# A change to a kernel

A Trainium2 kernel in raw Bass. Each change is traced through the code before it is run; then its result is given, and at the end why.

## The inputs

From the reference program:

~~~python
D_MODEL = 1024
BATCH = 1
SEQ = 1024
DEPTH = 1
GRID_W = 64
CTX_LEN = 256
D_RWKV = 512
D_CONV = 512
RWKV_HEAD = 64
RWKV_HEADS = D_RWKV // RWKV_HEAD
CONV_WIDTH = 3
LORA_W = 64
LORA_A = 64
LORA_G = 128
N_EXPERTS = 16
EC_CAPACITY = 2
D_EXPERT = 1024
NORM_EPS = 1e-6
GN_EPS = 64e-5
RWKV_COLS = 3 * D_RWKV + LORA_W + LORA_A + LORA_G
CONV_COLS = 3 * D_CONV
D_IN = RWKV_COLS + CONV_COLS
HEAD_DIM = 64
A_HEADS = D_MODEL // (2 * HEAD_DIM)
A_KV_HEADS = max(1, A_HEADS // 4)
A_WINDOW = 128
B_HEADS = D_MODEL // (2 * HEAD_DIM)
B_PATTERNS = ((128, 1), (512, 4), (2048, 16))
BLOCK = 128
ROPE_THETA = 10000.0
EPS = 1e-6
NEG = -1e30
A_WIDTH = A_HEADS * HEAD_DIM
A_KV_WIDTH = A_KV_HEADS * HEAD_DIM
B_WIDTH = B_HEADS * HEAD_DIM
MIX_WIDTH = A_WIDTH + B_WIDTH
IN_SPLITS = (A_WIDTH, A_KV_WIDTH, A_KV_WIDTH, A_WIDTH, B_WIDTH, B_WIDTH, B_WIDTH, B_WIDTH)
IN_WIDTH = sum(IN_SPLITS)
_drawn_inputs = setup_inputs
def setup_inputs(seed=0):
    out = dict(first_inputs(seed))
    for name, value in second_inputs(seed + 1).items():
        if name != "x":
            out[name + "_2"] = value
    return out
def setup_inputs(seed=0):
    import zlib
    import numpy as np
    out = dict(_drawn_inputs(seed))
    spreads = {}
    factors = {'c_ctx': 3.86,
     'norm1_g': 5.147,
     'norm2_g': 8.0,
     'w_lora_up': 22.987,
     'a0': 2.817,
     'k_k': 24.163,
     'k_a': 5.674,
     'gn_g': 64.0,
     'gn_b': 64.0,
     'final_g': 2.77,
     'norm_gain_2': 3.054,
     'q_norm_a_2': 8.0,
     'k_norm_a_2': 8.0,
     'sinks_a_2': 200.0,
     'q_norm_b_2': 8.0,
     'k_norm_b_2': 8.0}
    for name, (base, spread) in spreads.items():
        noise = np.random.default_rng([zlib.crc32(name.encode()), seed]).standard_normal(out[name].shape)
        drawn = base * np.exp(spread * noise) if base else spread * noise
        out[name] = __import__('jax').numpy.asarray(drawn.astype(out[name].dtype))
    for name, factor in factors.items():
        out[name] = (out[name] * factor).astype(out[name].dtype)
    return out
~~~

## The kernel

This version passes the check below. Parts that the changes do not touch are left out, as marked.

~~~python
from contextlib import ExitStack
import numpy as np
import concourse.bass as bass
from concourse import mybir
F32 = mybir.dt.float32
F32R = mybir.dt.float32r
U32 = mybir.dt.uint32
ALU = mybir.AluOpType
ACT = mybir.ActivationFunctionType
AX = mybir.AxisListType.X
P = 128
D = 1024
KT = D // P
T = 1024
TT = T // P
# ... lines 16 to 34 left out
def _constants():
# ... lines 36 to 53 left out
    parts["eps"] = np.full((P, 1), EPS)
# ... lines 55 to 91 left out
class Chain:
    def __init__(self, eng, sem):
        self.eng, self.sem, self.n = eng, sem, 0
    def __call__(self, ins):
        self.n += 1
        ins.then_inc(self.sem, 1)
        self.eng.wait_ge(self.sem, self.n)
# ... lines 99 to 112 left out
def sems(nc, signals, *names):
    return [signals.new(n) for n in names]
def ring_sems(nc, signals, name, n):
    return [signals.new(f"{name}{i}") for i in range(n)]
def phase_project(nc, g, ctx0):
    NB = 4
    NX = TA // P
    WR, SR, RR, MR = 2, 3, 4, 2
# ... lines 121 to 135 left out
    with ExitStack() as ctx:
# ... lines 137 to 145 left out
        rs = sb(nc, ctx, "x_rs", [P, NX])
        w = sb(nc, ctx, "w_in_ring", [P, WR, KT, P])
        with ExitStack() as early:
            more = sb(nc, early, "x_more", [P, 5, D])
        wh = sb(nc, ctx, "w_in_hi", [P, SR, KT, P], F32R)
        wl = sb(nc, ctx, "w_in_lo", [P, SR, KT, P], F32R)
# ... lines 152 to 164 left out
        loaded, rows_t, cols, sig_ok, cond_ok = sems(nc, ctx0, "par_loaded", "par_turned", "par_cols", "par_sig", "par_cond")
        ada_in = ring_sems(nc, ctx0, "ada_in", NB)
        parts_ok, part_ok, summed, modded = sems(nc, ctx0, "ada_parts", "ada_part_taken", "ada_summed", "ada_done")
        x_in = ring_sems(nc, ctx0, "pj_x_in", NX)
        w_l = ring_sems(nc, ctx0, "pj_w_in", WR)
        stored = ring_sems(nc, ctx0, "pj_stored", 3)
        (sumsq, scaled, turned, put_v, put_a, ready, prod, copied, mixed, ksq_ok, khead, kk_ok, chain_v,
         khread, kcopied, rooted, kroot, h_hi, h_lo, w_hi, w_lo, vturned, vcopied) = sems(nc, ctx0, "pj_sumsq", "pj_scaled", "pj_turned", "pj_put_v", "pj_put_a", "pj_ready", "pj_prod",
# ... lines 173 to 185 left out
        def _(sp):
            def load_w(n):
                kind, j = order[n]
                if n >= WR:
                    sp.wait_ge(w_lo, n - WR + 1)
                at = column(kind, j)
                sp.dma_start(w[:, n % WR, :, :], win[:, :, at:at + P]).then_inc(w_l[n % WR], 16)
# ... lines 193 to 202 left out
            for b in range(NB):
                if b == NB - 1:
                    for n in range(WR):
                        load_w(n)
                sp.dma_start(ada[:, b, :, :], adaw[:, :, b * 512:(b + 1) * 512]).then_inc(ada_in[b], 16)
            for n in range(WR, NT):
# ... lines 209 to 229 left out
        def split_w(act, n):
            act.wait_ge(w_l[n % WR], 16 * (n // WR + 1))
# ... lines 232 to 235 left out
            act.activation(wh[:, n % SR, :, :], w[:, n % WR, :, :], ACT.Copy).then_inc(w_hi, 1)
        @block.scalar
        def _(act):
# ... lines 239 to 257 left out
            for i in range(NX):
# ... lines 259 to 261 left out
                act.activation(rs[:, i:i + 1], ss[:, i:i + 1], ACT.Sqrt, scale=1.0 / D, bias=g.c("eps")).then_inc(rooted, 1)
# ... lines 263 to 265 left out
            for b in range(NB):
                if b == NB - 1:
                    for n in range(WR):
# ... lines 269 to 278 left out
            for n in range(WR, SR):
# ... lines 280 to 287 left out
            for n in range(NT):
# ... lines 289 to 301 left out
                if n in HEADS:
                    for q, (lo, hi) in enumerate(THIRDS):
                        act.wait_ge(khread, 3 * HEADS.index(n) + q + 1)
                        act.activation(ksq[:, lo:hi], ksq[:, lo:hi], ACT.Sqrt).then_inc(kroot, 1)
# ... lines 306 to 312 left out
        def _(dve):
            step = Chain(dve, chain_v)
            def split_lo(n):
                dve.wait_ge(w_hi, n + 1)
                if n == 0:
                    dve.wait_ge(turned, NX)
                dve.tensor_tensor(wl[:, n % SR, :, :], w[:, n % WR, :, :], wh[:, n % SR, :, :], ALU.subtract).then_inc(w_lo, 1)
# ... lines 320 to 343 left out
            for i in range(NX):
                dve.wait_ge(rooted, i + 1)
                step(dve.reciprocal(rs[:, i:i + 1], rs[:, i:i + 1]))
                dve.tensor_scalar(xin[i], xin[i], rs[:, i:i + 1], None, ALU.mult).then_inc(scaled, 1)
# ... lines 348 to 350 left out
            for b in range(NB):
                if b == NB - 1:
                    for n in range(WR):
# ... lines 354 to 359 left out
            for k in range(KT):
# ... lines 361 to 365 left out
                dve.tensor_tensor(hTl[:, k, :], xT[:, k, :], hTh[:, k, :], ALU.subtract).then_inc(h_lo, 1)
            for n in range(WR, SR):
# ... lines 368 to 426 left out
        def _(pe):
# ... lines 428 to 475 left out
            for n in range(NT):
                kind, j = order[n]
                pe.wait_ge(w_lo, n + 1)
# ... lines 479 to 481 left out
                parts = ((wl, hTh), (wh, hTl), (wh, hTh))
# ... lines 483 to 506 left out
def phase_wkv(nc, g, ctx0):
# ... lines 508 to 531 left out
    with ExitStack() as ctx:
# ... lines 533 to 573 left out
        up_in, zeroed, tanh_ok, halved, fade_done, chain_v, chain_a, chain_p = sems(
# ... lines 575 to 667 left out
        def _(act):
            act.activation(g.lora[0:64, :], g.lora[0:64, :], ACT.Tanh).then_inc(tanh_ok, 1)
            step = Chain(act, chain_a)
# ... lines 671 to 761 left out
        def _(dve):
# ... lines 763 to 814 left out
            def sums(s):
# ... lines 816 to 819 left out
                dve.tensor_tensor(v.x[0:C], v.pi[0:C], v.sw[0:C], ALU.subtract)
                n = mark(dve.tensor_tensor(v.x[C:P], over_tokens(v.pi[C:P, :, C - 1]), v.pi[C:P], ALU.subtract))
# ... lines 822 to 1047 left out
def phase_heads_out(nc, g, ctx0, blocks):
# ... lines 1049 to 1059 left out
    with ExitStack() as ctx:
# ... lines 1061 to 1074 left out
        multiplied, taken_part, summed, taken, row_in = sems(
            nc, ctx0, "ada_multiplied", "ada_part_taken2", "ada_summed2", "ada_taken_second", "ada_row_in")
        adaw = g.i["ada_w"].rearrange("l (k p) n -> p (l k) n", p=P)
        loaded, chain_v = sems(nc, ctx0, "ho_loaded", "ho_chain")
# ... lines 1079 to 1081 left out
        lora_ok, xg_ok, picked, a_read, kk_ok, squared, inverted, raised, rks_ok, shifted = sems(
# ... lines 1083 to 1087 left out
        def freed(eng, kind, i):
            eng.wait_ge(free[bank(kind, i)], seq[kind, i] // NBANK + 1)
# ... lines 1090 to 1202 left out
        def _(act):
# ... lines 1204 to 1234 left out
            act.activation(std[:, :], g.ps[bank("var", 0)][0:C, :], ACT.Sqrt, scale=1.0 / HD, bias=g.c("gn_eps")[0:C]).then_inc(free[bank("var", 0)], 1)
# ... lines 1236 to 1320 left out
def phase_mix_out(nc, g, ctx0):
    with ExitStack() as ctx:
        wraw, g1, w_in = g.wraw, g.g1, g.w_out_in
        wh = sb(nc, ctx, "w_out_hi", [P, KT, D], F32R)
        wl = sb(nc, ctx, "w_out_lo", [P, KT, D], F32R)
# ... lines 1326 to 1331 left out
        rs = sb(nc, ctx, "x1_rs", [P, TT])
# ... lines 1333 to 1337 left out
        w_hi, w_lo, m_hi, m_lo, rw_in, chain_v, chain_a = sems(
# ... lines 1339 to 1342 left out
        prod, x1_ok, sumsq, xn_ok, turned, h2_ok, logit, ex_ok, shifted, aff_ok, aff_t = sems(
# ... lines 1344 to 1355 left out
        def _(sp):
            sp.dma_start(rw[:, :, :], g.i["router_w"].rearrange("l (k p) n -> p (l k) n", p=P)).then_inc(rw_in, 16)
            for k in range(3, KT):
                sp.wait_ge(w_lo, k - 2)
# ... lines 1360 to 1371 left out
        def _(pool):
            for t in range(TT):
# ... lines 1374 to 1376 left out
                pool.tensor_tensor(ml[:, t % 2, 0:4, :], g.yT[:, :, t * P:(t + 1) * P], mh[:, t % 2, 0:4, :], ALU.subtract)
                pool.tensor_tensor(ml[:, t % 2, 4:8, :], g.bT[:, :, t * P:(t + 1) * P], mh[:, t % 2, 4:8, :], ALU.subtract).then_inc(m_lo, 1)
        @block.tensor
        def _(pe):
# ... lines 1381 to 1395 left out
            for t in range(TT):
# ... lines 1397 to 1399 left out
                for k in range(KT):
                    if t == 0:
                        pe.wait_ge(w_lo, k + 1)
                    for p, (lhs, rhs) in enumerate(((ml, wh), (mh, wl), (mh, wh))):
# ... lines 1404 to 1421 left out
        def _(act):
# ... lines 1423 to 1428 left out
            for k in range(KT):
# ... lines 1430 to 1432 left out
                act.activation(wh[:, k, :], wraw[:, k % 3, :], ACT.Copy).then_inc(w_hi, 1)
            for t in range(TT):
                act.wait_ge(x1_ok, t + 1)
                act.activation(sq[:, :], x1[:, t % 2, :], ACT.Square, accum_out=ss[:, t:t + 1]).then_inc(chain_a, 1)
                act.wait_ge(chain_a, t + 1)
                act.activation(rs[:, t:t + 1], ss[:, t:t + 1], ACT.Sqrt, scale=1.0 / D, bias=g.c("eps")).then_inc(sumsq, 1)
# ... lines 1439 to 1450 left out
        def _(dve):
            step = Chain(dve, chain_v)
            for k in range(KT):
                dve.wait_ge(w_hi, k + 1)
                dve.tensor_tensor(wl[:, k, :], wraw[:, k % 3, :], wh[:, k, :], ALU.subtract).then_inc(w_lo, 1)
            step(dve.tensor_scalar(g.a2[:, :], g.mod[:, 32:40, 0], 1.0, None, ALU.add))
            step(dve.tensor_tensor(g.a2[:, :], g.a2[:, :], g.p("norm2_g"), ALU.mult))
            for t in range(TT):
# ... lines 1459 to 1471 left out
                step(dve.reciprocal(rs[:, t:t + 1], rs[:, t:t + 1]))
                dve.tensor_scalar(xn[:, t % 2, :], x1[:, t % 2, :], rs[:, t:t + 1], None, ALU.mult).then_inc(xn_ok, 1)
# ... lines 1474 to 1478 left out
            dve.tensor_tensor(aff[:, :, :], lg, wide(mx[:, :]), ALU.subtract).then_inc(shifted, 1)
# ... lines 1480 to 1487 left out
def phase_experts(nc, g, ctx0):
    RING, RH = 6, 6
    PARTS = 4
    PART = KT // PARTS
# ... lines 1492 to 1498 left out
    with ExitStack() as ctx:
        w = sb(nc, ctx, "exp_w", [P, RING, PART, D])
        wl = sb(nc, ctx, "exp_w_lo", [P, RH, PART, D], F32R)
        wh = sb(nc, ctx, "exp_w_hi", [P, RH, PART, D], F32R)
# ... lines 1503 to 1519 left out
        (w_read, hi_ok, lo_ok, xs_t, xs_put, xs_hi, xs_ok, sig, gs, hid_ok, hid_t, hid_hi, hidT_ok, o_ok, added, top, top_t, later, flipped, picked, chain_v) = sems(
# ... lines 1521 to 1539 left out
        def _(pool):
# ... lines 1541 to 1544 left out
            for n in range(RH):
                pool.wait_ge(hi_ok, n + 1)
                pool.tensor_tensor(wl[:, n, :, :], w[:, n, :, :], wh[:, n, :, :], ALU.subtract).then_inc(lo_ok, 1)
# ... lines 1548 to 1560 left out
        def _(pe):
# ... lines 1562 to 1577 left out
            def product(kind, e, bank, lhs_hi, lhs_lo):
                for h in range(PARTS):
                    n = place[kind, e, h]
                    pe.wait_ge(lo_ok, n + 1)
                    for k in range(PART):
                        kk = h * PART + k
                        for p, (lhs, wide) in enumerate(((lhs_lo, wh[:, n % RH]), (lhs_hi, wl[:, n % RH]), (lhs_hi, wh[:, n % RH]))):
# ... lines 1585 to 1614 left out
        def _(act):
            def split(n):
                act.wait_ge(w_in[n % RING], 16 * (n // RING + 1))
                if n >= RH:
                    act.wait_ge(w_read, n - RH + 1)
                for k in range(PART):
                    last = act.activation(wh[:, n % RH, k, :], w[:, n % RING, k, :], ACT.Copy)
                last.then_inc(hi_ok, 1)
# ... lines 1623 to 1630 left out
            for n in range(RH):
                split(n)
            put_xs(0)
            for n in range(1, len(loads) + 1):
# ... lines 1635 to 1649 left out
                if n + RH - 1 < len(loads):
                    split(n + RH - 1)
        @block.vector
        def _(dve):
            step = Chain(dve, chain_v)
            def split(n):
                dve.wait_ge(hi_ok, n + 1)
                if n >= RH:
                    dve.wait_ge(w_read, n - RH + 1)
                dve.tensor_tensor(wl[:, n % RH, :, :], w[:, n % RING, :, :], wh[:, n % RH, :, :], ALU.subtract).then_inc(lo_ok, 1)
            def split_xs(e):
                dve.wait_ge(xs_hi, e + 1)
                dve.tensor_tensor(xsl[:, :, :], xsT[:, :, :], xsh[:, :, :], ALU.subtract).then_inc(xs_ok, 1)
            def split_hid(e):
                dve.wait_ge(hid_hi, e + 1)
                for q in range(2):
                    last = dve.tensor_tensor(hidl[:, 4 * q:4 * q + 4, :].rearrange("p k t -> p (k t)"), g.ps[q][:, :],
                                             hidh[:, 4 * q:4 * q + 4, :].rearrange("p k t -> p (k t)"), ALU.subtract)
# ... lines 1668 to 1678 left out
            dve.wait_ge(flipped, 1)
            value, index = g.ps[6][:, 0:NE], g.ps[6][:, NE:2 * NE]
            dve.tensor_tensor(taken[:, :], halves[:, 0, 0], value, ALU.is_ge)
            step(dve.scalar_tensor_tensor(offset[:, :], halves[:, 0, 1], -float(T // 2), index, ALU.add, ALU.subtract))
            dve.tensor_tensor(g.valsT[:, :], halves[:, 0, 0], value, ALU.max)
            step(dve.tensor_tensor(offset[:, :], offset[:, :], taken[:, :], ALU.mult))
            step(dve.scalar_tensor_tensor(offset[:, :], index, float(T // 2), offset[:, :], ALU.add, ALU.add))
            dve.tensor_copy(g.idxT[:, :], offset[:, :]).then_inc(picked, 1)
            split_xs(0)
            dve.wait_ge(lo_ok, RH)
            for n in range(1, len(loads) + 1):
                kind, e = tasks.get(n, ("", 0))
                if kind == "gate":
                    for q in range(2):
                        s = slice(q * 512, (q + 1) * 512)
                        dve.wait_ge(sig, 2 * e + q + 1)
                        if e >= 1:
                            dve.wait_ge(hid_t, e)
                        dve.tensor_tensor(hid[:, s], sg[:, s], g.ps[2 + q][:, :], ALU.mult).then_inc(gs, 1)
                if kind == "up":
                    dve.wait_ge(gs, 2 * e + 2)
                    dve.wait_ge(w_read, n)
                    for q in range(2):
                        s = slice(q * 512, (q + 1) * 512)
                        last = dve.tensor_tensor(hid[:, s], hid[:, s], g.ps[4 + q][:, :], ALU.mult)
                    last.then_inc(hid_ok, 1)
                    if e + 1 < NE:
                        split_xs(e + 1)
                if kind == "down":
                    dve.wait_ge(w_read, n)
                    if e >= 2:
                        dve.wait_ge(added, 16 * (e - 1))
                    for q in range(2):
                        s = slice(q * 512, (q + 1) * 512)
                        last = dve.scalar_tensor_tensor(o[:, e % 2, s], g.ps[6 + q][:, :], g.valsT[:, e:e + 1], g.g2[:, s], ALU.mult, ALU.mult)
                    last.then_inc(o_ok, 1)
                turned = 0 if (kind, e) == ("up", 0) else e + 1 if kind == "down" and e + 1 < NE else -1
                if turned >= 0:
                    split_hid(turned)
                if n + RH - 1 < len(loads):
                    split(n + RH - 1)
BLOCKS = [(0, 512, "qa"), (512, 256, "kva"), (768, 512, "ga"), (1280, 512, "qb"), (1792, 512, "kb"), (2816, 512, "gb"),
          (2304, 512, "vb")]
AH, AKV, BH = 8, 2, 8
def phase_second_project(nc, g, ctx0):
    NB = len(BLOCKS)
    HT = TT // 2
    tiles = [(n, half * HT + t) for half in range(2) for n in range(NB) for t in range(HT)]
    pieces = [(half * NB + n, k) for half in range(2) for n in range(NB) for k in range(KT)]
    WR, SR = 4, 14
    AT = {HT: 2 * HT, HT + 1: 2 * HT + 2, HT + 2: 5 * HT, HT + 3: 5 * HT + 2}
    LATER = {m: t for t, m in AT.items()}
    with ExitStack() as ctx:
        hTh = sb(nc, ctx, "h3_hi", [P, HT, KT, P], F32R)
        hTl = sb(nc, ctx, "h3_lo", [P, HT, KT, P], F32R)
        wh = sb(nc, ctx, "w2_hi", [P, SR, 512], F32R)
        wl = sb(nc, ctx, "w2_lo", [P, SR, 512], F32R)
        hss = sb(nc, ctx, "h_ss", [P, 8])
        hrs = sb(nc, ctx, "h_rs", [P, 8])
        A, B = (g.mixT[:, 4 * i:4 * i + 4, :].rearrange("p t n -> p (t n)") for i in range(2))
        w = A[:, 0:WR * 512].rearrange("p (r n) -> p r n", r=WR)
        gt = A[:, WR * 512:(WR + 2) * 512].rearrange("p (r n) -> p r n", r=2)
        ng = A[:, (WR + 2) * 512:(WR + 4) * 512].rearrange("p (a n) -> p a n", a=2)
        free = slice(T // 2, T)
        x = [g.qaT[:, 0:2, free], g.qaT[:, 2:4, free], g.qbT[:, 0:2, free], g.qbT[:, 2:4, free]]
        xn = [g.kbT[:, 0:2, free], g.kbT[:, 2:4, free]]
        fg = g.kaT[:, 0:2, free]
        turns = sb(nc, ctx, "gain_by_rope", [P, HT, 2, HD])
        ss = sb(nc, ctx, "cb_ss", [P, 2, TT])
        rs = sb(nc, ctx, "cb_rs", [P, 2, TT])
        rope = B[:, 0:1024].rearrange("p (t q c) -> p t q c", t=TT, q=4)
        gains = B[:, 1024:1280].rearrange("p (i d) -> p i d", d=HD)
        sq = B[:, 1280:1792]
        qn = B[:, 1792:2816].rearrange("p (r n) -> p r n", r=2)
        qr = B[:, 2816:3840].rearrange("p (r n) -> p r n", r=2)
        h_in = ring_sems(nc, ctx0, "sp_h_in", HT)
        x_in = ring_sems(nc, ctx0, "cb_x_in", HT)
        x_later = ring_sems(nc, ctx0, "cb_x_later_in", HT)
        x2_out = ring_sems(nc, ctx0, "cb_x2_stored", HT)
        rows_in, h_out, rooted, ok, rooted2, scaled, turned, h_hi, h_lo, chain_a = sems(
# ... lines 1759 to 1765 stand in the diff
        block = ctx.enter_context(nc.Block())
        x_v = g.moe.rearrange("(t p) (a n) -> t p a n", p=P, a=2)
        x2_v = g.x2_rows.rearrange("t p (a n) -> t p a n", a=2)
        def parts_of(t):
            return (hTh[:, t], hTl[:, t]) if t < HT else (g.hh[:, :, :], g.hl[:, :, :])
        ROT = ("qa", "kva", "qb", "kb")
        rots = [(n, t) for n, t in tiles if BLOCKS[n][2] in ROT]
        rot_no = {x: i for i, x in enumerate(rots)}
        gates = [(n, t) for n, t in tiles if BLOCKS[n][2] in ("ga", "gb")]
        gate_no = {x: i for i, x in enumerate(gates)}
# ... lines 1776 to 1781 stand in the diff
                if k < KT - 1:
                    eng.wait_ge(released, (KT - 1) * blk + k + 1)
                else:
                    eng.wait_ge(prod, HT * (blk + 1))
        @block.sync
        def _(sp):
            sp.dma_start(x[0], x_v[0]).then_inc(x_in[0], 16)
            for q, (blk, k) in enumerate(pieces):
# ... lines 1790 to 1796 stand in the diff
                    sp.dma_start(rope[:, :, :, :], g.i["rope"].rearrange("p (t q c) -> p t q c", t=TT, q=4)).then_inc(tab_in, 16)
                    for i, name in enumerate(("q_norm_a_2", "k_norm_a_2", "q_norm_b_2", "k_norm_b_2")):
                        sp.dma_start(gains[:, i, :], g.i[name].to_broadcast([P, HD])).then_inc(gain_in, 16)
        @block.gpsimd
        def _(pool):
            def load_h(t):
                pool.wait_ge(h_out, 32 * (t - HT + 1))
                pool.wait_ge(prod, HT * (NB - 1) + t - HT + 1)
                for part, dst in ((0, hTh), (1, hTl)):
                    pool.dma_start(dst[:, t % HT, :, :].rearrange("p k t -> p (k t)"), g.h3[part, t - HT]).then_inc(h_in[t % HT], 16)
            def store_x2(t):
                pool.wait_ge(ok, t + 1)
                pool.dma_start(x2_v[t], x[t % HT]).then_inc(x2_out[t % HT], 16)
            def load_x(t):
                pool.wait_ge(x2_out[t % HT], 16)
                pool.wait_ge(scaled, t - HT + 1)
                pool.dma_start(x[t % HT], x_v[t]).then_inc(x_later[t % HT], 16)
            def store_h(t):
                pool.wait_ge(h_lo, t + 1)
# ... lines 1816 to 1821 stand in the diff
                if blk == 1 and k < HT:
                    store_x2(k)
                if blk == 1 and k >= HT:
                    load_x(k)
                for t, m in AT.items():
                    at = KT * (m // HT + 1) + 2 * (m % HT)
                    if q == at + 2:
                        store_x2(t)
                    if q == at + 5:
                        store_h(t)
                if blk == NB and k in (2, 5):
                    load_h(HT + k // 3)
                if blk == NB and k == KT - 1:
                    load_h(HT + 2)
                    load_h(HT + 3)
        @block.tensor
        def _(pe):
            def turn(i):
                n, t = rots[i]
                pe.wait_ge(rot, i + 1)
                if i >= 2:
                    pe.wait_ge(rput, i - 1)
                bank = g.ps[4 + i % 2]
                for k in range(4 if BLOCKS[n][2] != "kva" else 2):
                    mm = pe.transpose(bank[:, k * P:(k + 1) * P], qr[:, i % 2, k * P:(k + 1) * P], g.c("ident"))
                mm.then_inc(rturned, 1)
            def turn_rows(t):
                pe.wait_ge(scaled, t + 1)
                if t >= 1:
                    pe.wait_ge(h_lo, t)
                v = xn[t % 2].rearrange("p a (k n) -> p a k n", n=P)
                for k in range(KT):
                    mm = pe.transpose(g.ps[6 + k // 4][:, (k % 4) * P:(k % 4 + 1) * P], v[:, k // 4, k % 4], g.c("ident"))
                mm.then_inc(turned, 1)
            turn_rows(0)
            for m, (n, t) in enumerate(tiles):
                blk, cols = m // HT, BLOCKS[n][1]
                if m < HT:
                    pe.wait_ge(h_lo, t + 1)
                    if t + 1 < HT:
                        turn_rows(t + 1)
                elif n == 0:
                    pe.wait_ge(h_in[t % HT], 32)
                if m >= 4:
                    pe.wait_ge(taken, m - 3)
# ... lines 1867 to 1873 stand in the diff
                            f = t % HT
                            mm = pe.matmul(g.ps[m % 4][:, :], rhs[:, q % SR, f * P:(f + 1) * P], lhs[:, :, k, :], **at)
                        else:
                            mm = pe.matmul(g.ps[m % 4][:, 0:cols], lhs[:, t % HT, k, :], rhs[:, q % SR, 0:cols], **at)
                    if t % HT == HT - 1 and k < KT - 1:
                        mm.then_inc(released, 1)
                mm.then_inc(prod, 1)
                if m >= 2 and tiles[m - 2] in rot_no:
                    turn(rot_no[tiles[m - 2]])
                if m - 1 in LATER:
                    turn_rows(LATER[m - 1])
        @block.scalar
        def _(act):
            def split(q):
                act.wait_ge(w_in[q % WR], 16 * (q // WR + 1))
                wait_slot(act, q)
                act.activation(wh[:, q % SR, 0:width(q)], w[:, q % WR, 0:width(q)], ACT.Copy).then_inc(w_hi, 1)
            def store_gate(i):
                n, t = gates[i]
                act.wait_ge(taken, tiles.index((n, t)) + 1)
                half = t // HT
                act.dma_start(g.gates[t % HT + (0 if BLOCKS[n][2] == "ga" else 4)][:, half * 512:(half + 1) * 512],
                              gt[:, i % 2, :]).then_inc(g.gates_out[i % 2], 16)
            def root(t, j):
                act.wait_ge(ok, t + 1) if j else act.wait_ge((x_in if t < HT else x_later)[t % HT], 16)
                if not j and t >= 2:
                    act.wait_ge(turned, t - 1)
                act.activation(xn[t % 2], x[t % HT], ACT.Square, accum_out=ss[:, j, t:t + 1]).then_inc(chain_a, 1)
                root.n += 1
                act.wait_ge(chain_a, root.n)
                act.activation(rs[:, j, t:t + 1], ss[:, j, t:t + 1], ACT.Sqrt, scale=1.0 / D, bias=g.c("eps")).then_inc(rooted2 if j else rooted, 1)
            def high(t):
                act.wait_ge(turned, t + 1)
                if t > HT:
                    act.wait_ge(h_out, 32 * (t - HT))
                for i in range(2):
                    last = act.activation(parts_of(t)[0][:, 4 * i:4 * i + 4, :], g.ps[6 + i][:, :].rearrange("p (k t) -> p k t", t=P), ACT.Copy)
                last.then_inc(h_hi, 1)
            def store(i):
                n, t = rots[i]
                kind = BLOCKS[n][2]
                act.wait_ge(rturned, i + 1)
# ... lines 1916 to 1934 stand in the diff
                act.wait_ge(prod, m + 1)
                if kind in gain_of:
                    i = rot_no[n, t]
                    wide = 128 if kind == "kva" else 512
                    if i >= 1:
                        act.wait_ge(hsum, i)
                    act.activation(sq[:, 0:wide], bank[:, 0:wide], ACT.Square).then_inc(squared, 1)
                    act.wait_ge(hsum, i + 1)
                    act.activation(hrs[:, 0:wide // HD], hss[:, 0:wide // HD], ACT.Sqrt, scale=1.0 / HD, bias=g.c("eps")).then_inc(hroot, 1)
                elif kind in ("ga", "gb"):
                    i = gate_no[n, t]
                    if i >= 2:
                        act.wait_ge(g.gates_out[i % 2], 16 * (i // 2))
                    act.activation(gt[:, i % 2, :], bank[:, :], ACT.Sigmoid).then_inc(sig_ok, 1)
                if m >= 1 and tiles[m - 1] in gate_no:
                    store_gate(gate_no[tiles[m - 1]])
                if m == HT * NB:
                    for i in range(HT):
                        act.wait_ge(x2_out[i], 32)
                if m >= 2 and tiles[m - 2] in rot_no:
                    store(rot_no[tiles[m - 2]])
                if m - 2 in LATER:
                    high(LATER[m - 2])
                if m in LATER:
                    root(LATER[m], 0)
                    root(LATER[m], 1)
                for k in {0: (0, 1, 2), 1: (3, 4, 5), 2: (6, 7), 3: ()}[m % HT]:
                    if m // HT + 1 < 2 * NB:
                        split(KT * (m // HT + 1) + k)
            for r in range(2):
                act.wait_ge(g.gates_out[r], 16 * len(gates) // 2)
        @block.vector
        def _(dve):
            step = Chain(dve, chain_v)
            def final_norm(t):
                dve.wait_ge(rooted, t + 1)
                step(dve.reciprocal(rs[:, 0, t:t + 1], rs[:, 0, t:t + 1]))
                dve.scalar_tensor_tensor(x[t % HT], x[t % HT], rs[:, 0, t:t + 1], fg, ALU.mult, ALU.mult).then_inc(ok, 1)
            def second_norm(t):
                dve.wait_ge(rooted2, t + 1)
                step(dve.reciprocal(rs[:, 1, t:t + 1], rs[:, 1, t:t + 1]))
                dve.scalar_tensor_tensor(xn[t % 2], x[t % HT], rs[:, 1, t:t + 1], ng, ALU.mult, ALU.mult).then_inc(scaled, 1)
            def low(t):
                dve.wait_ge(h_hi, t + 1)
                for i in range(2):
# ... lines 1980 to 1993 stand in the diff
            dve.wait_ge(tab_in, 16)
            for m, (n, t) in enumerate(tiles):
                kind, bank = BLOCKS[n][2], g.ps[m % 4]
                if m == HT * NB:
                    for i in range(HT):
                        dve.wait_ge(x2_out[i], 32)
                    dve.wait_ge(h_out, 32 * HT)
                if kind in gain_of:
                    i = rot_no[n, t]
                    nh = 2 if kind == "kva" else 8
                    wide = nh * HD
                    dve.wait_ge(squared, i + 1)
                    dve.tensor_reduce(hss[:, 0:nh], sq[:, 0:wide].rearrange("p (h d) -> p h d", d=HD), AX, ALU.add).then_inc(hsum, 1)
                    dve.wait_ge(hroot, i + 1)
                    step(dve.reciprocal(hrs[:, 0:nh], hrs[:, 0:nh]))
                    if kind == "kva":
                        dve.tensor_copy(g.va[:, t, :], bank[:, 128:256])
                    q = qn[:, i % 2, 0:wide].rearrange("p (h d) -> p h d", d=HD)
                    if t % HT == 0:
                        step(dve.tensor_tensor(turns[:, :, :, :].rearrange("p t a d -> p (t a) d"),
                                               rope[:, t:t + HT, :, :].rearrange("p t (a b) c -> p (t a) (b c)", a=2),
                                               gains[:, gain_of[kind], :].unsqueeze(1).to_broadcast([P, 2 * HT, HD]), ALU.mult))
                    dve.tensor_tensor(q, bank[:, 0:wide].rearrange("p (h d) -> p h d", d=HD),
                                      hrs[:, 0:nh].unsqueeze(2).to_broadcast([P, nh, HD]), ALU.mult).then_inc(taken, 1)
                    dve.wait_ge(taken, m + 1)
                    if kind == "kva":
                        twice = qr[:, i % 2, 0:2 * wide].rearrange("p (h c d) -> p h c d", c=2, d=HD)
                        o = twice[:, :, 0]
                    else:
                        o = qr[:, i % 2, :].rearrange("p (h d) -> p h d", d=HD)
                    cos, sin = (turns[:, t % HT, a, :].unsqueeze(1).to_broadcast([P, nh, HD]) for a in range(2))
                    if i >= 2:
                        dve.wait_ge(rturned, i - 1)
                    dve.tensor_tensor(o, q, cos, ALU.mult)
                    step(dve.tensor_tensor(q, q, sin, ALU.mult))
                    half = HD // 2
                    for h in range(2):
                        last = dve.tensor_tensor(o[:, :, h * half:(h + 1) * half], o[:, :, h * half:(h + 1) * half],
                                                 q[:, :, (1 - h) * half:(2 - h) * half], ALU.add)
                    if kind == "kva":
                        step(last)
                        last = dve.tensor_copy(twice[:, :, 1], o)
                    last.then_inc(rot, 1)
                elif kind == "vb":
                    dve.wait_ge(prod, m + 1)
                    dve.tensor_copy(g.vb[:, t, :], bank[:, :]).then_inc(taken, 1)
                else:
                    i = gate_no[n, t]
                    dve.wait_ge(sig_ok, i + 1)
                    dve.tensor_tensor(gt[:, i % 2, :], gt[:, i % 2, :], bank[:, :], ALU.mult).then_inc(taken, 1)
                if m - 2 in LATER:
                    low(LATER[m - 2])
                if m in LATER:
                    final_norm(LATER[m])
                    second_norm(LATER[m])
def phase_second_attend(nc, g, ctx0):
    pairs = [(0, hp, t) for hp in range(AH // 2) for t in range(TT)] + [(1, hp, t) for t in range(TT) for hp in range(BH // 2)]
    NPAIR = len(pairs)
    with ExitStack() as ctx:
        bias = sb(nc, ctx, "bias_sb", [P, T + 2 * P])
        sinks = sb(nc, ctx, "sinks_sb", [P, AH])
        nsink = sb(nc, ctx, "sinks_neg", [P, AH])
        sa = sb(nc, ctx, "scores_a", [P, 2, AH, 2 * P + 1])
        s = sb(nc, ctx, "scores", [P, 4, T])
        pr = sb(nc, ctx, "probs", [P, 4, T + 1])
        pT = sb(nc, ctx, "probsT", [P, 4, KT, P])
        m = sb(nc, ctx, "row_max", [P, 4, 2])
        l = sb(nc, ctx, "row_sum", [P, 8])
        (loaded, sunk, qk, part, maxed, exped, pturned, pcopied_v, pcopied_a, pv, chain_v, out_ok, normed) = sems(
            nc, ctx0, "at_loaded", "at_sunk", "at_scores", "at_part", "at_max", "at_exp", "at_turned", "at_copied_v", "at_copied_a",
            "at_pv", "at_chain", "at_out", "at_normed")
        gates_in = ring_sems(nc, ctx0, "at_gates_in", KT)
        block = ctx.enter_context(nc.Block())
        def keys(i):
            b, hp, t = pairs[i // 2]
            lo = 0 if b else max(0, t - 1)
            return lo, t + 1 - lo
        def parts(i):
            n = keys(i)[1] * P
            return [(c, min(n, c + 512)) for c in range(0, n, 512)]
# ... lines 2074 to 2077 left out
        def split(i):
            n = keys(i)[1]
            return n if not pairs[i // 2][0] else min(4, n) if n > 4 else 0
# ... lines 2081 to 2135 left out
        def _(act):
# ... lines 2137 to 2146 left out
            def copy(i):
                n, c = keys(i)[1], split(i)
# ... lines 2149 to 2163 left out
        def _(dve):
# ... lines 2165 to 2189 left out
            def put(i):
                n, c = keys(i)[1], split(i)
# ... lines 2192 to 2222 left out
def phase_second_out(nc, g, ctx0):
    with ExitStack() as ctx:
        wh = sb(nc, ctx, "w_out2_hi", [P, KT, D], F32R)
        wl = sb(nc, ctx, "w_out2_lo", [P, KT, D], F32R)
# ... lines 2227 to 2232 left out
        w_hi, w_lo, m_hi, m_lo, prod, ok = sems(
# ... lines 2234 to 2237 left out
        def _(sp):
            for k in range(3, KT):
                sp.wait_ge(w_lo, k - 2)
# ... lines 2241 to 2255 left out
        def _(pe):
            for t in range(TT):
# ... lines 2258 to 2260 left out
                for k in range(KT):
                    if t == 0:
                        pe.wait_ge(w_lo, k + 1)
                    for p, (lhs, rhs) in enumerate(((ml, wh), (mh, wl), (mh, wh))):
# ... lines 2265 to 2269 left out
        def _(pool):
            for t in range(TT):
# ... lines 2272 to 2274 left out
                pool.tensor_tensor(ml[:, t % 2, :, :], g.mixT[:, :, t * P:(t + 1) * P], mh[:, t % 2, :, :], ALU.subtract).then_inc(m_lo, 1)
        @block.scalar
        def _(act):
            def split(t):
                if t >= 2:
                    act.wait_ge(prod, t - 1)
                act.activation(mh[:, t % 2, :, :], g.mixT[:, :, t * P:(t + 1) * P], ACT.Copy).then_inc(m_hi, 1)
            split(0)
            for k in range(KT):
                if k == 3:
                    split(1)
                act.wait_ge(w_in[k % 3], 16 * (k // 3 + 1))
                act.activation(wh[:, k, :], wraw[:, k % 3, :], ACT.Copy).then_inc(w_hi, 1)
            for t in range(2, TT):
                split(t)
        @block.vector
        def _(dve):
            for k in range(KT):
                dve.wait_ge(w_hi, k + 1)
                dve.tensor_tensor(wl[:, k, :], wraw[:, k % 3, :], wh[:, k, :], ALU.subtract).then_inc(w_lo, 1)
# ... lines 2295 to 2352 left out
        def c(name):
            at, n = CONST_AT[name]
            return g.const[:, at:at + n]
# ... lines 2356 to 2405 left out
~~~

## The check

Each version is built for the chip and then run in the instruction-level simulator with its race detector on. The run must end, and the outputs must be finite and agree with the reference within bounds. A version can fail by a data race, a semaphore race, a deadlock, NaN or inf, wrong values, a read of memory that it has not written, or a refusal by the build. The simulator fills memory that was never written with NaN and refuses most reads of bytes that still belong to an earlier tile.

## Change 1, to the kernel above

~~~diff
--- before.py
+++ after.py
@@ -1759,7 +1759,7 @@
             nc, ctx0, "cb_rows_in", "cb_h_stored", "cb_rooted", "cb_x2", "cb_rooted2", "cb_scaled", "cb_turned", "cb_h_hi",
             "cb_h_lo", "cb_chain_a")
         w_in = ring_sems(nc, ctx0, "sp_w_in", WR)
-        w_hi, w_lo, released = sems(nc, ctx0, "sp_w_hi", "sp_w_lo", "sp_w_read")
+        w_hi, w_lo, w_lo_first, released = sems(nc, ctx0, "sp_w_hi", "sp_w_lo", "sp_w_lo_first", "sp_w_read")
         (tab_in, gain_in, prod, squared, hroot, hsum, taken, rot, rturned, rput, chain_v, sig_ok) = sems(
             nc, ctx0, "sp_tab_in", "sp_gain_in", "sp_prod", "sp_squared", "sp_hroot", "sp_hsum", "sp_taken", "sp_rot",
             "sp_rturned", "sp_rput", "sp_chain", "sp_sig")
@@ -1776,6 +1776,11 @@
         gain_of = {"qa": 0, "kva": 1, "qb": 2, "kb": 3}
         def width(q):
             return BLOCKS[pieces[q][0] % NB][1]
+        def wait_lo(eng, q):
+            if q < KT and q % 2:
+                eng.wait_ge(w_lo_first, q // 2 + 1)
+            else:
+                eng.wait_ge(w_lo, q // 2 + 1 if q < KT else q - KT // 2 + 1)
         def wait_slot(eng, q):
             if q >= SR:
                 blk, k = pieces[q - SR]
@@ -1790,7 +1795,7 @@
                 if 1 <= q < HT:
                     sp.dma_start(x[q], x_v[q]).then_inc(x_in[q], 16)
                 if q >= WR:
-                    sp.wait_ge(w_lo, q - WR + 1)
+                    wait_lo(sp, q - WR)
                 at = BLOCKS[blk % NB][0]
                 sp.dma_start(w[:, q % WR, 0:width(q)], g.i["w_in_2"][0, k * P:(k + 1) * P, at:at + width(q)]).then_inc(w_in[q % WR], 16)
                 if q == WR - 1:
@@ -1816,6 +1821,8 @@
                 for part, src in ((0, g.hh), (1, g.hl)):
                     pool.dma_start(g.h3[part, t - HT], src[:, :, :].bitcast(F32).rearrange("p k t -> p (k t)")).then_inc(h_out, 16)
             for q, (blk, k) in enumerate(pieces):
+                if q < KT and q % 2:
+                    continue
                 pool.wait_ge(w_hi, q + 1)
                 wait_slot(pool, q)
                 pool.tensor_tensor(wl[:, q % SR, 0:width(q)], w[:, q % WR, 0:width(q)], wh[:, q % SR, 0:width(q)], ALU.subtract).then_inc(w_lo, 1)
@@ -1867,7 +1874,7 @@
                 for k in range(KT):
                     q = KT * blk + k
                     if t % HT == 0:
-                        pe.wait_ge(w_lo, q + 1)
+                        wait_lo(pe, q)
                     for p, (lhs, rhs) in enumerate(((hTl, wh), (hTh, wl), (hTh, wh))):
                         at = dict(start=(k == 0 and p == 0), stop=(k == KT - 1 and p == 2))
                         if BLOCKS[n][2] in ("ga", "gb"):
@@ -1916,19 +1923,30 @@
                 k = 2 if kind == "kva" else 4
                 dst = {"qa": g.qaT, "kva": g.kaT, "qb": g.qbT, "kb": g.kbT}[kind]
                 act.activation(dst[:, :, t * P:(t + 1) * P], g.ps[4 + i % 2][:, 0:k * P].rearrange("p (k t) -> p k t", k=k), ACT.Copy).then_inc(rput, 1)
-            root.n = 0
+            root.n = 1
             act.dma_start(fg, g.i["final_g"].rearrange("(b a n) -> b a n", b=1, a=2).to_broadcast([P, 2, 512])).then_inc(rows_in, 16)
             act.dma_start(ng, g.i["norm_gain_2"].rearrange("b (a n) -> b a n", a=2).to_broadcast([P, 2, 512])).then_inc(rows_in, 16)
-            for i in range(HT + 2):
-                if i < HT:
-                    root(i, 0)
-                if 1 <= i < HT + 1:
-                    root(i - 1, 1)
-                if i < 4:
-                    split(2 * i)
-                    split(2 * i + 1)
-                if i >= 2:
-                    high(i - 2)
+            act.activation(rs[:, 0, 0:1], g.c("eps"), ACT.Sqrt).then_inc(chain_a, 1)
+            split(0)
+            root(0, 0)
+            split(1)
+            root(0, 1)
+            root(1, 0)
+            split(2)
+            high(0)
+            split(3)
+            root(1, 1)
+            split(4)
+            split(5)
+            high(1)
+            root(2, 0)
+            split(6)
+            split(7)
+            root(2, 1)
+            root(3, 0)
+            high(2)
+            root(3, 1)
+            high(3)
             for m, (n, t) in enumerate(tiles):
                 kind = BLOCKS[n][2]
                 bank = g.ps[m % 4]
@@ -1980,14 +1998,26 @@
                     hi, lo = (h[:, 4 * i:4 * i + 4, :] for h in parts_of(t))
                     last = dve.tensor_tensor(lo, g.ps[6 + i][:, :].rearrange("p (k t) -> p k t", t=P), hi, ALU.subtract)
                 last.then_inc(h_lo, 1)
+            def first_low(q):
+                dve.wait_ge(w_hi, q + 1)
+                dve.tensor_tensor(wl[:, q, 0:width(q)], w[:, q % WR, 0:width(q)], wh[:, q, 0:width(q)], ALU.subtract).then_inc(w_lo_first, 1)
             dve.wait_ge(rows_in, 32)
-            for i in range(HT + 2):
-                if i < HT:
-                    final_norm(i)
-                if 1 <= i < HT + 1:
-                    second_norm(i - 1)
-                if i >= 2:
-                    low(i - 2)
+            final_norm(0)
+            first_low(1)
+            second_norm(0)
+            final_norm(1)
+            first_low(3)
+            low(0)
+            second_norm(1)
+            first_low(5)
+            low(1)
+            final_norm(2)
+            first_low(7)
+            second_norm(2)
+            final_norm(3)
+            low(2)
+            second_norm(3)
+            low(3)
             dve.wait_ge(gain_in, 64)
             for i in (0, 2):
                 step(dve.tensor_scalar(gains[:, i, :], gains[:, i, :], HD ** -0.5, None, ALU.mult))
~~~

### Trace

1. The hunks in order:
   - Sems: one new semaphore, `w_lo_first`.
   - `wait_lo(eng, q)`: maps piece q to a value on `w_lo` or `w_lo_first`.
   - Sync: the load of piece q into `w[:, q % 4]` now waits through `wait_lo(sp, q - WR)`.
   - Pool: `continue` for odd q below 8.
   - PE: `wait_lo(pe, q)` before the first use of piece q.
   - ACT: `root.n = 1`, a Sqrt of `g.c("eps")` into `rs[:, 0, 0:1]` incrementing `chain_a`, and a new order of `root`, `split`, `high`.
   - DVE: `first_low(q)` writes `wl[:, q]` for q = 1, 3, 5, 7, with a new order of `final_norm`, `second_norm`, `low`.

2. Counting. Pool handles q = 0, 2, 4, 6, 8, 9, ..., so `w_lo` reaches 1, 2, 3, 4, 5, 6. `wait_lo` asks 0→1, 2→2, 4→3, 6→4, 8→8-4+1=5, 9→6. There are 14*8 = 112 pieces; the last, q=111, asks 108, and Pool increments 112-4 = 108 times. DVE increments `w_lo_first` for 1, 3, 5, 7, giving 1, 2, 3, 4; `q // 2 + 1` asks 1, 2, 3, 4. Each semaphore has one incrementing engine, and the Trainium skill's page on TensorE calls ScalarE, VectorE and GpSimdE queues strict FIFO. A wait therefore cannot be met by the wrong piece. The counts agree.

3. What does the `continue` skip besides the subtraction? For q<8, blk is 0, so the `blk == 1` and `blk == NB` branches are false. `AT` = {4:8, 5:10, 6:20, 7:22} gives `at` = 24, 28, 48, 52, and the triggers `at + 2` and `at + 5` are all above 8. No store or load is lost.

4. Can a slot of `w` be overwritten under `first_low`? Load 5 refills slot 1 and waits `w_lo_first` ≥ 1, which is `first_low(1)` complete. That one waited `w_hi` ≥ 2, so ACT's read is also over. Load 7 (slot 3) waits 2, load 9 (slot 1) waits 3, load 11 (slot 3) waits 4. Load 4 waits `w_lo` ≥ 1, load 6 waits 2, load 8 waits 3, load 12 waits 5 (piece 8). Every previous reader has finished. On `w_in[1]`, load 5 is issued only after load 1's full 16 was seen by `split(1)`, so two loads never share the semaphore in flight.

5. The slots of `wl` and `wh`. `first_low` uses index q directly, at most 7, below SR=14, so it equals `q % SR`. Who writes `wh[:, q]` first? `split(q)`, and `dve.wait_ge(w_hi, q + 1)` covers it as well as the loaded `w`. Width is 512, since block 0 is `(0, 512, "qa")`. The reuse comes at q=15 into slot 1: `wait_slot` takes pieces[1]=(0,1) and waits `released` ≥ 2. PE increments that at m=3, after its own `wait_lo` on `w_lo_first` ≥ 1. So Pool's later write to `wl` and ACT's later write to `wh` are ordered behind DVE's write and read. Pieces 17, 19, 21 wait `released` ≥ 4, 6 and, for 21 (pieces[7], k = KT-1), `prod` ≥ 4. That closes both the overwrite and the read-before-overwrite questions.

6. Is the DVE subtraction legal? Two SBUF inputs, both starting at partition 0, and an F32R SBUF output; `low` already writes F32R from DVE. No quadrant mismatch arises. VectorE and GpSimd may block one another over the shared port, as the skill's SBUF page says, but that costs time only.

7. The added Sqrt. Its input is one column, matching `rs[:, 0, 0:1]`; `eps` is 1e-6, so the root is finite. It brings `chain_a` to 1. `root(0, 0)` then adds a Square increment, sets `root.n` to 2 and waits 2, so both are complete before the second write of `rs[:, 0, 0:1]`. DVE reads that column only after `rooted` ≥ 1. Every later `root`, including those from `LATER`, keeps the offset of one. Had `root.n` stayed 0, the accumulator read would have been unordered; it did not.

8. Deadlock, first part. ACT: warm Sqrt, split 0, root(0,0), split 1, root(0,1) waiting `ok` ≥ 1. DVE: final_norm(0) gives `ok` 1, first_low(1) needs `w_hi` 2 from split 1, which lies before root(0,1). second_norm(0) then follows `rooted2` 1. ACT root(1,0) lets final_norm(1) run. split 2, then high(0) needs `turned` 1: PE turn_rows(0) needs `scaled` 1, already given. split 3 uses load 3, which waits on nothing; first_low(3) runs, low(0) runs on `h_hi` 1. ACT root(1,1) needs `ok` 2, given by final_norm(1). second_norm(1) follows.

9. Deadlock, second part. split 4 needs load 4, which needs Pool's piece 0; split 5 needs load 5, which needs first_low(1). first_low(5) sees `w_hi` 6. PE at m=0 has `h_lo` 1 and `scaled` 2, so turn_rows(1) gives `turned` 2; high(1) and low(1) pass. PE then sits in m=0 until pieces 0 to 7 are split. Does anything before split 7 need a later PE step? root(2,0) needs `turned` ≥ 1; split 6 needs load 6 (Pool piece 2); split 7 needs load 7 (`w_lo_first` ≥ 2). None does. first_low(7) stands after final_norm(2), which needs only root(2,0), and before second_norm(2). PE's m=0 can finish.

10. Deadlock, last part. root(2,1) needs `ok` 3, then second_norm(2) gives `scaled` 3. root(3,0) needs `turned` ≥ 2. PE at m=1 has `h_lo` 2 and runs turn_rows(2); high(2) passes. final_norm(3) has `rooted` 4, low(2) has `h_hi` 3, root(3,1) has `ok` 4, second_norm(3) gives `scaled` 4. PE at m=2 runs turn_rows(3) with `h_lo` 3 before its matmuls and before `turn(0)`, so high(3) and low(3) finish. No cycle remains.

11. Shared `xn` and PSUM in the new order. root(2,0) rewrites `xn[0]` after `turned` ≥ 1, root(3,0) rewrites `xn[1]` after `turned` ≥ 2, so PE has read both. `second_norm(t)` writes `xn[t % 2]` after `rooted2`, behind ACT's second Square. Banks 6 and 7: PE rewrites them for t after `h_lo` ≥ t, and `low` follows `h_hi`, so ACT and DVE never touch them together. `first_low` touches no PSUM.

12. One semaphore more. This phase names 46 now; `phase_project` names about 50. The allocator's lines are left out, so the total cannot be formed, and nothing printed shows a shortage.

13. Weighing: no fault was found. The riskiest new access is DVE's write of `wl[:, 1]` with Pool's rewrite at q=15, closed by PE's `wait_lo(pe, q)` followed by `released` in `wait_slot`; next is the refill of `w`, closed by `wait_lo(sp, q - WR)`. The subtraction yields the same values on either engine. The forecast is that the version passes.

Verdict before the run: it passes the check (chance of passing: 93 in 100).

### Result

The version passed the check.

## Why change 1 passed

A near version deadlocked:

~~~text
DeadlockException: Deadlock detected!
simulate(): machine quiescent with 40 timeline(s) still parked — deadlock:
  core 0 I-20188: parked on SemWait { wait: SyncWait { sync_type: semaphore, id: 136, ant_name: Some("sp_w_lo"), wait_mode: sem_ge_imm, wait_value: Some(7), wait_reg: None }, receive_overhead_ns: 0 }
  core 0 I-20406: parked on SemWait { wait: SyncWait { sync_type: semaphore, id: 135, ant_name: Some("sp_w_hi"), wait_mode: sem_ge_imm, wait_value: Some(7), wait_reg: None }, receive_overhead_ns: 35 }
[cut]
~~~

From that version to this one (the hunks that bear on the fault; 5 others are left out):

~~~diff
--- before.py
+++ after.py
@@ -1868,5 +1875,5 @@
                     q = KT * blk + k
                     if t % HT == 0:
-                        pe.wait_ge(w_lo, q + 1)
+                        wait_lo(pe, q)
                     for p, (lhs, rhs) in enumerate(((hTl, wh), (hTh, wl), (hTh, wh))):
                         at = dict(start=(k == 0 and p == 0), stop=(k == KT - 1 and p == 2))
@@ -1921,23 +1928,23 @@
             act.dma_start(ng, g.i["norm_gain_2"].rearrange("b (a n) -> b a n", a=2).to_broadcast([P, 2, 512])).then_inc(rows_in, 16)
             act.activation(rs[:, 0, 0:1], g.c("eps"), ACT.Sqrt).then_inc(chain_a, 1)
-            for q in range(2):
-                split(q)
+            split(0)
             root(0, 0)
+            split(1)
             root(0, 1)
             root(1, 0)
+            split(2)
             high(0)
+            split(3)
             root(1, 1)
-            split(2)
-            split(3)
-            root(2, 0)
-            high(1)
-            root(2, 1)
             split(4)
             split(5)
+            high(1)
+            root(2, 0)
+            split(6)
+            split(7)
+            root(2, 1)
             root(3, 0)
             high(2)
             root(3, 1)
-            split(6)
-            split(7)
             high(3)
             for m, (n, t) in enumerate(tiles):
~~~

The place that could break is PE's first tile. At m = 0 PE waits for `h_lo` 1, runs `turn_rows(1)`, then walks k = 0 to 7 and needs all eight weight pieces. `turn_rows(2)` comes only at m = 1. `high(2)` waits `turned` ≥ 3, so ACT must issue `split(6)` and `split(7)` before `high(2)`. The new order does so: both stand between `root(2, 0)` and `root(2, 1)`. `high(1)`, ahead of them, needs only `turned` 2, which PE gives before its matmuls.

The near version put `split(6)` and `split(7)` after `high(2)` and `root(3, 1)`. ACT waits for `turned` 3, PE waits in m = 0 for piece 6, and Pool waits for its split. The message shows `sp_w_lo` parked at 7 (piece 6, Sync's old `q - WR + 1` for q = 10) and `sp_w_hi` parked at 7 (Pool's `q + 1` for q = 6). ACT's and PE's own parks are not in the printed part, so those links come from the code.

The DVE share needs care too: `first_low(7)` needs `w_hi` 8, and `split(7)` precedes every ACT step that waits on a later DVE step. `w_lo_first` does not cure the cycle; the position of the splits does. The deciding rule, from the code, is in-order issue per engine plus these waits.

On a chip. No chip run of this version is shown, and a pass in the simulator leaves that open.

The trace in hindsight. The forecast was right. Step 9 decided it: "PE then sits in m=0 until pieces 0 to 7 are split", followed by the test that nothing before `split(7)` needs a later PE step. That is exactly the property the near version lacks. Steps 8 and 10 complete the walk.

The recounts hold: 108 increments of `w_lo`, 4 of `w_lo_first`, 46 semaphores in the phase. Step 12's "about 50" for `phase_project` rests on left-out lines, since `TA` is not printed, and its doubt about the semaphore supply is settled by the pass. Step 13 ranks the rewrite of `wl` as the riskiest place; the near run shows a break in ACT's order, which step 9 had already closed.

To carry over. When weight splits and row steps are reordered on one engine, check that every split the first PE tile consumes is issued before any wait on a transpose that PE performs only after that tile.
